# Reordering around the gate projection's first units and the memory attention: weight sums, norm turn, emits, the deferred aside and a min-reduction dependency

A Trainium2 kernel in Tile, reviewed for correctness before it was run.

## The reference

~~~python
import jax, jax.numpy as jnp
from jax import lax
import numpy as np
D_MODEL = 1024
BATCH = 1
SEQ = 1024
DEPTH = 1
MEM_LEN = 256
CHUNK = 128
SG_GROUPS = 8
SG_GROUP_DIM = 64
SG_WIDTH = SG_GROUPS * SG_GROUP_DIM
MLA_HEADS = 8
MLA_NOPE = 64
MLA_ROPE = 32
MLA_V = 64
MLA_QK = MLA_NOPE + MLA_ROPE
MLA_Q_RANK = 384
MLA_KV_RANK = 256
MLA_WIDTH = MLA_HEADS * MLA_V
MEM_HEADS = 4
MEM_HEAD_DIM = 128
MEM_WIDTH = MEM_HEADS * MEM_HEAD_DIM
N_BRANCH = 3
D_FF = 2816
ROPE_BASE = 10000.0
EPS = 1e-6
Q_BLOCK = 128
NEG = -1e30
COL_U = 0
COL_V = COL_U + SG_WIDTH
COL_CQ = COL_V + SG_WIDTH
COL_CKV = COL_CQ + MLA_Q_RANK
COL_KR = COL_CKV + MLA_KV_RANK
COL_QM = COL_KR + MLA_ROPE
COL_GATE = COL_QM + MEM_WIDTH
IN_COLS = COL_GATE + N_BRANCH * D_MODEL
kernel_name = "hybrid_gated_sgu_mla_memxattn_macaron"
def rmsnorm(x, g):
    xf = x.astype(jnp.float32)
    y = xf * lax.rsqrt(jnp.mean(xf * xf, axis=-1, keepdims=True) + EPS)
    return (y * g.astype(jnp.float32)).astype(x.dtype)
def layernorm(x, g, b):
    xf = x.astype(jnp.float32)
    mu = jnp.mean(xf, axis=-1, keepdims=True)
    xc = xf - mu
    y = xc * lax.rsqrt(jnp.mean(xc * xc, axis=-1, keepdims=True) + EPS)
    return (y * g.astype(jnp.float32) + b.astype(jnp.float32)).astype(x.dtype)
def rope(x, positions):
    half = x.shape[-1] // 2
    inv = ROPE_BASE ** (-jnp.arange(half, dtype=jnp.float32) / half)
    ang = positions.astype(jnp.float32)[:, :, None] * inv
    cos = jnp.cos(ang)[:, :, None, :]
    sin = jnp.sin(ang)[:, :, None, :]
    x1 = x[..., :half].astype(jnp.float32)
    x2 = x[..., half:].astype(jnp.float32)
    return jnp.concatenate([x1 * cos - x2 * sin, x2 * cos + x1 * sin], axis=-1).astype(x.dtype)
def swiglu(x, w_gu, w_down):
    g, u = jnp.split(x @ w_gu, 2, axis=-1)
    return (jax.nn.silu(g) * u) @ w_down
def spatial_gating(u, v, ln_g, ln_b, w_s, b_s):
    B, S, _ = v.shape
    nc = S // CHUNK
    v = layernorm(v, ln_g, ln_b).reshape(B, nc, CHUNK, SG_GROUPS, SG_GROUP_DIM)
    causal = jnp.tril(jnp.ones((CHUNK, CHUNK), dtype=bool))
    w = jnp.where(causal[None], w_s, jnp.zeros_like(w_s))
    mixed = jnp.einsum('gts,bcsgd->bctgd', w, v) + b_s.T[None, None, :, :, None]
    return u * mixed.reshape(B, S, SG_WIDTH)
def causal_block_attention(q, k, v):
    B, S, H, Dqk = q.shape
    Dv = v.shape[-1]
    nb = S // Q_BLOCK
    scale = Dqk ** -0.5
    qb = q.reshape(B, nb, Q_BLOCK, H, Dqk).transpose(1, 0, 2, 3, 4)
    kpos = jnp.arange(S)
    def one_block(args):
        i, qi = args
        s = jnp.einsum('bqhd,bkhd->bhqk', qi, k).astype(jnp.float32) * scale
        qpos = i * Q_BLOCK + jnp.arange(Q_BLOCK)
        mask = kpos[None, :] <= qpos[:, None]
        s = jnp.where(mask[None, None], s, NEG)
        p = jax.nn.softmax(s, axis=-1)
        return jnp.einsum('bhqk,bkhd->bqhd', p.astype(v.dtype), v)
    out = lax.map(one_block, (jnp.arange(nb), qb))
    return out.transpose(1, 0, 2, 3, 4).reshape(B, S, H * Dv)
def mla(c_q, c_kv, k_rope, positions, cq_norm, w_uq, ckv_norm, w_ukv, q_norm, k_norm):
    B, S, _ = c_q.shape
    q = (rmsnorm(c_q, cq_norm) @ w_uq).reshape(B, S, MLA_HEADS, MLA_QK)
    q = rmsnorm(q, q_norm)
    q = jnp.concatenate([q[..., :MLA_NOPE], rope(q[..., MLA_NOPE:], positions)], axis=-1)
    kv = (rmsnorm(c_kv, ckv_norm) @ w_ukv).reshape(B, S, MLA_HEADS, MLA_NOPE + MLA_V)
    k_nope, v = kv[..., :MLA_NOPE], kv[..., MLA_NOPE:]
    k_pe = jnp.broadcast_to(k_rope[:, :, None, :], (B, S, MLA_HEADS, MLA_ROPE))
    k = rmsnorm(jnp.concatenate([k_nope, k_pe], axis=-1), k_norm)
    k = jnp.concatenate([k[..., :MLA_NOPE], rope(k[..., MLA_NOPE:], positions)], axis=-1)
    return causal_block_attention(q, k, v)
def memory_attention(q_m, mem, mem_norm, w_kv, q_norm, k_norm):
    B, S, _ = q_m.shape
    q = rmsnorm(q_m.reshape(B, S, MEM_HEADS, MEM_HEAD_DIM), q_norm)
    kv = rmsnorm(mem, mem_norm) @ w_kv
    M = mem.shape[1]
    k = rmsnorm(kv[..., :MEM_WIDTH].reshape(B, M, MEM_HEADS, MEM_HEAD_DIM), k_norm)
    v = kv[..., MEM_WIDTH:].reshape(B, M, MEM_HEADS, MEM_HEAD_DIM)
    s = jnp.einsum('bshd,bmhd->bhsm', q, k).astype(jnp.float32) * (MEM_HEAD_DIM ** -0.5)
    p = jax.nn.softmax(s, axis=-1)
    return jnp.einsum('bhsm,bmhd->bshd', p.astype(v.dtype), v).reshape(B, S, MEM_WIDTH)
def setup_inputs(seed: int = 0) -> dict:
    key = jax.random.key(seed)
    ks = iter(jax.random.split(key, 40))
    def nrm(shape, scale):
        return jax.random.normal(next(ks), shape, jnp.float32) * scale
    def gain(n):
        return 1.0 + nrm((DEPTH, n), 0.05)
    L = DEPTH
    d = D_MODEL
    x = nrm((BATCH, SEQ, d), 1.0)
    mem = nrm((BATCH, MEM_LEN, d), 1.0)
    offset = jax.random.randint(next(ks), (BATCH, 1), 0, 1024, dtype=jnp.int32)
    positions = offset + jnp.arange(SEQ, dtype=jnp.int32)[None, :]
    return {
        "x": x,
        "mem": mem,
        "positions": positions,
        "ffn1_norm": gain(d),
        "ffn1_w_gu": nrm((L, d, 2 * D_FF), d ** -0.5),
        "ffn1_w_down": nrm((L, D_FF, d), D_FF ** -0.5),
        "mix_norm": gain(d),
        "w_in": nrm((L, d, IN_COLS), d ** -0.5),
        "b_gate": nrm((L, N_BRANCH * d), 0.02),
        "sg_ln_g": gain(SG_WIDTH),
        "sg_ln_b": nrm((L, SG_WIDTH), 0.02),
        "sg_w": nrm((L, SG_GROUPS, CHUNK, CHUNK), 0.5 * CHUNK ** -0.5),
        "sg_b": 1.0 + nrm((L, SG_GROUPS, CHUNK), 0.1),
        "mla_cq_norm": gain(MLA_Q_RANK),
        "mla_w_uq": nrm((L, MLA_Q_RANK, MLA_HEADS * MLA_QK), MLA_Q_RANK ** -0.5),
        "mla_ckv_norm": gain(MLA_KV_RANK),
        "mla_w_ukv": nrm((L, MLA_KV_RANK, MLA_HEADS * (MLA_NOPE + MLA_V)), MLA_KV_RANK ** -0.5),
        "mla_q_norm": gain(MLA_QK),
        "mla_k_norm": gain(MLA_QK),
        "mem_norm": gain(d),
        "mem_w_kv": nrm((L, d, 2 * MEM_WIDTH), d ** -0.5),
        "mem_q_norm": gain(MEM_HEAD_DIM),
        "mem_k_norm": gain(MEM_HEAD_DIM),
        "w_branch_a": nrm((L, SG_WIDTH, d), SG_WIDTH ** -0.5),
        "w_branch_b": nrm((L, MLA_WIDTH, d), MLA_WIDTH ** -0.5),
        "w_branch_c": nrm((L, MEM_WIDTH, d), MEM_WIDTH ** -0.5),
        "w_out": nrm((L, d, d), d ** -0.5),
        "ffn2_norm": gain(d),
        "ffn2_w_gu": nrm((L, d, 2 * D_FF), d ** -0.5),
        "ffn2_w_down": nrm((L, D_FF, d), D_FF ** -0.5),
    }
def reference(x, mem, positions, ffn1_norm, ffn1_w_gu, ffn1_w_down, mix_norm, w_in, b_gate,
              sg_ln_g, sg_ln_b, sg_w, sg_b, mla_cq_norm, mla_w_uq, mla_ckv_norm, mla_w_ukv,
              mla_q_norm, mla_k_norm, mem_norm, mem_w_kv, mem_q_norm, mem_k_norm,
              w_branch_a, w_branch_b, w_branch_c, w_out, ffn2_norm, ffn2_w_gu, ffn2_w_down):
    B, S, _ = x.shape
    for l in range(DEPTH):
        x = x + 0.5 * swiglu(rmsnorm(x, ffn1_norm[l]), ffn1_w_gu[l], ffn1_w_down[l])
        h = rmsnorm(x, mix_norm[l])
        z = h @ w_in[l]
        u = jax.nn.gelu(z[..., COL_U:COL_V], approximate=False)
        v = jax.nn.gelu(z[..., COL_V:COL_CQ], approximate=False)
        y_a = spatial_gating(u, v, sg_ln_g[l], sg_ln_b[l], sg_w[l], sg_b[l])
        y_b = mla(z[..., COL_CQ:COL_CKV], z[..., COL_CKV:COL_KR], z[..., COL_KR:COL_QM], positions,
                  mla_cq_norm[l], mla_w_uq[l], mla_ckv_norm[l], mla_w_ukv[l],
                  mla_q_norm[l], mla_k_norm[l])
        y_c = memory_attention(z[..., COL_QM:COL_GATE], mem, mem_norm[l], mem_w_kv[l],
                               mem_q_norm[l], mem_k_norm[l])
        gates = jax.nn.sigmoid(z[..., COL_GATE:] + b_gate[l]).reshape(B, S, N_BRANCH, D_MODEL)
        merged = (gates[:, :, 0] * (y_a @ w_branch_a[l])
                  + gates[:, :, 1] * (y_b @ w_branch_b[l])
                  + gates[:, :, 2] * (y_c @ w_branch_c[l]))
        x = x + merged @ w_out[l]
        x = x + 0.5 * swiglu(rmsnorm(x, ffn2_norm[l]), ffn2_w_gu[l], ffn2_w_down[l])
    return x
_drawn_inputs = setup_inputs
def setup_inputs(seed=0):
    import zlib
    import numpy as np
    out = dict(_drawn_inputs(seed))
    spreads = {}
    factors = {'ffn1_norm': 2.752,
     'b_gate': 8.0,
     'sg_ln_g': 53.845,
     'sg_ln_b': 200.0,
     'mla_cq_norm': 8.0,
     'mla_ckv_norm': 8.0,
     'mla_q_norm': 8.0,
     'mla_k_norm': 8.0,
     'mem_norm': 8.0,
     'mem_q_norm': 8.0,
     'mem_k_norm': 8.0,
     'ffn2_norm': 3.354,
     'sg_b': 8.0}
    for name, (base, spread) in spreads.items():
        noise = np.random.default_rng([zlib.crc32(name.encode()), seed]).standard_normal(out[name].shape)
        drawn = base * np.exp(spread * noise) if base else spread * noise
        out[name] = __import__('jax').numpy.asarray(drawn.astype(out[name].dtype))
    for name, factor in factors.items():
        out[name] = (out[name] * factor).astype(out[name].dtype)
    return out
~~~

## The kernel before

This version passed the check below.

Parts that the change does not touch are left out, as marked.

~~~python
from contextlib import ExitStack, nullcontext
import concourse.bass as bass
import concourse.tile as tile
from concourse import mybir
from concourse._compat import with_exitstack
from concourse.masks import make_identity
F32 = mybir.dt.float32
F32R = mybir.dt.float32r
BF16 = mybir.dt.bfloat16
I32 = mybir.dt.int32
ACT = mybir.ActivationFunctionType
ALU = mybir.AluOpType
AXX = mybir.AxisListType.X
P = 128
D = 1024
S = 1024
DT = D // P
NT = S // P
F = 2816
FT = F // P
SGW = 512
SGG = 8
H = 8
NOPE = 64
ROPE = 32
QK = NOPE + ROPE
VD = 64
QR = 384
KVR = 256
MH = 4
MD = 128
ML = 256
EPS = 1e-6
NEG = -1e30
MAGIC = 1.5 * 2.0**23
ZQ = 3 * DT
ZU = ZQ + MH
ZC = ZU + SGW // P
ZB = ZC + 2
LW = KVR + ROPE + P
RW = (LW + SGW) // 2
RSQRT = 1573622528.0
class Kernel:
    def __init__(self, ctx, tc, a, out):
        self.tc, self.nc, self.a, self.out, self.last, self.hold, self.queue = tc, tc.nc, a, out, None, None, None
        pool = lambda name, bufs=1, **k: ctx.enter_context(tc.tile_pool(name=name, bufs=bufs, **k))
# ... lines 47 to 54 left out
    def h4(self, dt=F32):
        return self.hp.tile([P, 2, 512], dt, name="h4", tag="h", bufs=16)
# ... lines 57 to 59 left out
    def x4(self, dt=F32):
        return self.xp.tile([P, 2, 512], dt, name="x4", tag="x", bufs=10)
    def split_pair(self, room=None):
        return tuple((room or self.x4)(F32R).rearrange("p a w -> p (a w)") for _ in range(2))
    def raw(self):
        return self.wp.tile([P, D], F32, name="raw", tag="raw", bufs=3)
    def wide(self, tag):
        return self.wp.tile([P, D], F32R, name=tag, tag=tag, bufs=5)
    def row(self):
        return self.tp.tile([P, 512], F32, name="t", tag="t", bufs=6)
    def fetch(self, src, rooms=()):
        n, width = src.shape[1:]
        per, rooms = D // width, list(rooms)
# ... lines 73 to 92 left out
    def mm(self):
        return self.pm.tile([P, 2, 512], F32, name="mm", tag="mm", bufs=2)
    def single(self):
        return self.pm.tile([P, 512], F32, name="one", tag="one", bufs=4)
    def banks(self, name):
        return self.tc.tile_pool(name=name, bufs=1, space=bass.MemoryType.PSUM)
    def bank(self):
        return self.ps.tile([P, 512], F32, name="bank", tag="b", bufs=4)
# ... lines 101 to 119 left out
    def rsqrt_steps(self, v, n):
        nc = self.nc
        t = lambda dt, nm: self.small.tile([P, n], dt, name=nm, tag=nm)
# ... lines 123 to 137 left out
    def rms_steps(self, ss, n, width):
        v = self.small.tile([P, n], F32, name="rms_v", tag="rms_v")
# ... lines 140 to 152 left out
    def stat(self, nm, n):
        return self.small.tile([P, n], F32, name=nm, tag=nm)
    def bcast_row(self, pool, name, src, n, **k):
        t = pool.tile([P, n], F32, name=name, **k)
        self.nc.sync.dma_start(t, src.partition_broadcast(P))
        return t
    def constants(self):
        nc, const = self.nc, self.const
        self.ident = const.tile([P, P], F32, name="ident")
        make_identity(nc, self.ident)
        self.ones = const.tile([P, 1], F32, name="ones")
        nc.gpsimd.memset(self.ones, 1.0)
        warm = const.tile([P, 1], F32, name="warm")
# ... lines 166 to 170 left out
    def causal_mask(self, const):
        nc = self.nc
        ncols = NT * P
        self.mask = const.tile([P, ncols], F32, name="mask")
# ... lines 175 to 179 left out
    def late_constants(self):
        nc, a, const = self.nc, self.a, self.const
        def load(name, shape):
            t = const.tile(shape, F32, name="c_" + name)
# ... lines 184 to 191 left out
        self.gq_m = const.tile([P, 1], F32, name="gq_m")
        nc.gpsimd.tensor_scalar(self.gq_m, self.mq_g, -MD ** -0.5, None, op0=ALU.mult)
        self.pick = const.tile([P, 2], F32, name="pick")
# ... lines 195 to 199 left out
        for n in ("q", "k"):
            g = const.tile([QK, 1], F32, name=f"g_ev_{n}")
# ... lines 202 to 204 left out
            rope_g[n] = const.tile([P, ROPE], F32, name=f"rope_g_{n}")
            nc.sync.dma_start(rope_g[n], a[f"mla_{n}_norm"][NOPE:].partition_broadcast(P))
        pos = const.tile([P, NT], I32, name="pos_i")
        nc.sync.dma_start(pos, a["positions"])
        inv = const.tile([P, ROPE // 2], F32, name="inv")
# ... lines 210 to 212 left out
    def rope_tables(self, rope_g, pos_i, inv):
# ... lines 214 to 216 left out
        self.rope = {q: [const.tile([P, NT, half], F32, name=f"rope_{q}{i}") for i in range(4)] for q in ("q", "k")}
# ... lines 218 to 221 left out
        pos = const.tile([P, NT], F32, name="pos")
# ... lines 223 to 329 left out
    def after(self, i, first):
        self.tc.add_manual_dep(
# ... lines 332 to 348 left out
    def qkv(self, lat, asides, p1):
# ... lines 350 to 354 left out
        T = 2
        with tc.tile_pool(name="qkvp", bufs=1) as p:
            for i0 in range(0, NT, 2):
                k = p.tile([P, T, H, QK], F32, name="k", bufs=2)
                q = (p1 if i0 % 4 else p).tile([P, T, H, QK], F32, name="q")
# ... lines 360 to 457 left out
    def layer_norm(self, v, mark):
        nc = self.nc
        st = self.small.tile([P, 2, 6], F32, name="bn", tag="bn")
        mv = self.small.tile([P, 2, 2], F32, name="mv", tag="mv")
# ... lines 462 to 470 left out
    def sgu(self, rows, p, sink, aside):
        nc, a, tc = self.nc, self.a, self.tc
        v8 = lambda tag, hf, dt=F32R: (p if hf else self.pv).tile([P, 4, SGW], dt, name=tag)
# ... lines 474 to 541 left out
    def squares(self, srcs):
# ... lines 543 to 551 left out
        yield ts[0]
    def rounded(self, src, dst, scaled=None):
        nc = self.nc
        hi, lo = self.wide("whi"), self.wide("wlo")
# ... lines 556 to 559 left out
        yield
        if scaled:
            scaled(x)
        self.split(hi, lo, x)
        for d, t in zip(dst, (hi, lo)):
# ... lines 565 to 572 left out
    def weight_jobs(self):
        self.wkv = self.dram.tile([2, 4, 2, P, D], F32, name="wkv")
        jobs = [self.rounded(self.a["mem_w_kv"][g][:, 2 * c:2 * c + 2], self.wkv[g, c])
                for g in range(2) for c in range(4)]
        self.wqs = self.dram.tile([3, 2, P, H * QK], F32, name="wqs")
        self.wks = self.dram.tile([2, 2, P, D], F32, name="wks")
        self.wss = self.dram.tile([2, P, D], F32, name="wss")
# ... lines 580 to 595 left out
    def row_jobs(self):
        self.mrows = self.dram.tile([2, 2, P, D], F32, name="mrows")
        def scaled(n):
            def f(x):
                scale = self.norm_scale(self.m_r)
# ... lines 601 to 605 left out
            return f
        return [self.rounded(self.a["mem"][:, 4 * n:4 * n + 4], self.mrows[n], scaled(n)) for n in range(2)]
    def mem_squares(self):
        return self.squares([[(slice(0, P), self.a["mem"][:, 4 * n:4 * n + 4])] for n in range(2)])
    def mem_root(self, t):
# ... lines 611 to 613 left out
        self.m_r = self.const.tile([P, ML // P], F32, name="m_r")
# ... lines 615 to 618 left out
    def query_roots(self, pair, t):
# ... lines 620 to 623 left out
        if pair == 0:
            self.mq_r, self.mq_nr = (
                self.const.tile([P, NT * MH], F32, name=n).rearrange("p (t h) -> p t h", h=MH) for n in ("mq_r", "mq_nr"))
# ... lines 627 to 631 left out
    def latent_sums(self, t):
        self.cq_s = self.const.tile([P, NT], F32, name="cq_s")
        self.nc.vector.tensor_copy(self.cq_s, self.token_sums(t))
    def mem_rows(self):
        views = lambda ts: [t[:, i].rearrange("p (c m) -> p c m", m=ML)[:, c]
                            for t in ts for i in range(2) for c in range(2)]
        ts = [[self.h4(F32R) for _ in range(2)] for _ in range(2)]
        for t, src in zip(ts, self.mrows):
            for x, y in zip(t, src):
                self.nc.sync.dma_start(x.bitcast(F32).rearrange("p a w -> p (a w)"), y)
        return [views([t[i] for t in ts]) for i in range(2)]
    def mem_kv(self, mt, w):
# ... lines 644 to 651 left out
        ps = product(w + self.mem_weights(0, [None], 3))
        x = self.h4().rearrange("p a (h d) -> p a h d", h=MH)
        self.head_norm(x, [ps[:, 0], ps[:, 1]])
        kt, vv = (tuple(self.h4(F32R) for _ in range(2)) for _ in range(2))
        kt = tuple(t.rearrange("p a (b m) -> p (a b) m", b=2) for t in kt)
        w = self.mem_weights(1, [None] * 4)
# ... lines 658 to 664 left out
        yield
        self.split(vv[0], vv[1], ps)
        yield kt, vv
    def mem_weights(self, g, rooms, c0=0):
        out = []
        for c, room in enumerate(rooms):
            ts = room() if room else (self.wide("whi"), self.wide("wlo"))
            for t, src in zip(ts, self.wkv[g, c0 + c]):
                i = self.nc.sync.dma_start(t.bitcast(F32), src)
                if not room:
                    self.after(i, self.vd_mark)
            out += [tuple(t[:, i * 512:i * 512 + 512] for t in ts) for i in range(2)]
        return out
    def mem_queries(self, qs, half, first):
        c = slice(half * 512, half * 512 + 512)
        for ts, src in zip(qs, self.mq):
            for t, x in zip(ts, src):
                self.after(self.nc.sync.dma_start(t[:, c].bitcast(F32), x[:, c]), first)
    def mem_attention(self, qt, rooms, kt, vv, filler, after, aside):
        nc = self.nc
        r, nr = self.mq_r, self.mq_nr
        st = {}
        def scores(i, k):
            t = 2 * i + k
            sc = self.mm().rearrange("p a (b m) -> p (a b) m", b=2)
            for hh in range(MH):
                last = self.last
                first = self.mm3(
                    sc[:, hh], tuple(x[:, t * P:(t + 1) * P] for x in qt[hh]), tuple(x[:, hh] for x in kt),
                    True, True)
                if i == hh == 0:
                    self.after(first, last)
            mx = self.stat("m_mx", MH)
            nc.vector.tensor_reduce(mx, sc, axis=AXX, op=ALU.min)
            nc.vector.tensor_tensor(mx, mx, r[:, t], op=ALU.mult)
            pr = rooms[t % len(rooms)]
            sm = self.stat("m_sm", MH)
            for hh in range(MH):
                nc.scalar.activation(
                    pr[:, hh], sc[:, hh], ACT.Exp, bias=mx[:, hh:hh + 1], scale=nr[:, t, hh:hh + 1],
                    accum_out=sm[:, hh:hh + 1])
            rs = self.stat("m_rs", MH)
            nc.vector.reciprocal(rs, sm)
            nc.gpsimd.tensor_tensor(pr, pr, rs.unsqueeze(2).to_broadcast([P, MH, ML]), op=ALU.mult)
            st[i, k] = pr
        def turn(i, k):
            if k == 0:
                st[i] = [tuple(self.wide(n).rearrange("p (h q) -> p h q", h=MH) for n in ("whi", "wlo")) for _ in range(2)]
            pr = st.pop((i, k))
            for m in range(2):
                self.to_feature4(
                    tuple(t[:, :, k * P:(k + 1) * P] for t in st[i][m]),
                    [pr[:, hh, m * P:(m + 1) * P] for hh in range(MH)])
        def value(i):
            pt = st.pop(i)
            for pair in range(MH // 2):
                o = self.bank().rearrange("p (b q) -> p b q", b=2)
                for hh in (2 * pair, 2 * pair + 1):
                    for m in range(2):
                        s = tuple(t[:, m, hh * MD:(hh + 1) * MD] for t in vv)
                        self.mm3(o[:, hh % 2], s, tuple(t[:, hh] for t in pt[m]), m == 0, m == 1)
                for hh in (2 * pair, 2 * pair + 1):
                    self.split(*(t[:, 2 * i * P:2 * (i + 1) * P] for t in yt[hh]), o[:, hh % 2])
        S, T, V = scores, turn, value
        R = lambda: aside(behind=self.last)
        F = lambda: next(filler, None)
        Q = lambda half: self.mem_queries(qt, half, self.sig_mark)
        def A():
            self.hold = after
            F()
            self.hold = None
        yt = [self.split_pair(self.h4) for _ in range(MH)]
        for f, *x in (
                (A,), (A,), (Q, 0), (S, 0, 0), (A,), (Q, 1), (R,), (S, 0, 1), (F,), (F,), (T, 0, 0), (S, 1, 0), (F,), (T, 0, 1), (S, 1, 1),
                (F,), (V, 0), (F,), (T, 1, 0), (S, 2, 0), (F,), (T, 1, 1), (S, 2, 1), (F,), (V, 1), (F,), (T, 2, 0),
                (S, 3, 0), (F,), (T, 2, 1), (S, 3, 1), (F,), (V, 2), (F,), (T, 3, 0), (F,), (T, 3, 1), (F,), (V, 3)):
            f(*x)
        for _ in filler:
            pass
        return yt
    def to_feature4(self, dst, srcs):
        b = self.bank().rearrange("p (c t) -> p c t", c=4)
        for k, s in enumerate(srcs):
            self.nc.tensor.transpose(b[:, k], s, self.ident)
        self.split(dst[0], dst[1], b)
    def attention(self):
        nc, tc = self.nc, self.tc
        scale = QK ** -0.5
        vv = [self.h4(F32R).rearrange("p a (x s d) -> p (a x) s d", s=2, d=VD) for _ in range(NT)]
        for i in range(0, NT, 2):
            raw = self.raw().rearrange("p (t d) -> p t d", t=2)
            nc.sync.dma_start(raw, self.vd[:, i:i + 2])
            for t in range(2):
                v = vv[i + t]
                for o in range(2):
                    src = raw[:, t].rearrange("p (x o d) -> p x o d", o=2, d=VD)[:, :, o]
                    d = v.rearrange("p (x o) s d -> p x o s d", o=2)[:, :, o]
                    self.split(d[:, :, o], d[:, :, 1 - o], src)
        yt, st, qkt, pair, ysum, inv = [], {}, {}, {}, {}, {}
        with tc.tile_pool(name="att", bufs=1) as p:
            self.causal_mask(p)
# ... lines 766 to 768 left out
            def prepare(h):
                if h % 2 == 0:
                    for d, n in ((self.qd, "aq"), (self.kd, "ak")):
                        pair[n] = p.tile([P, NT, 2 * QK], F32, name=n, bufs=1)
                        nc.sync.dma_start(pair[n], d[h // 2])
                    yt.append(self.split_pair())
                qkt[h] = [tuple(x[:QK] for x in self.split_pair(self.h4)) for _ in range(2)]
                for i in range(0, NT, 4):
                    for n, dst in (("k", qkt[h][1]), ("q", qkt[h][0])):
# ... lines 778 to 782 left out
            def scores(h, j):
                qt, kt = qkt[h]
                prs = []
                if h % 2 == 0 and j == 0:
                    inv[h // 2] = self.small.tile([P, 2, NT], F32, name="a_rs", tag="a_rs")
                rs = inv[h // 2][:, h % 2, 2 * j:2 * j + 2]
                mx, = (self.stat(x, 2) for x in ("a_mx",))
                ns = []
                for t in range(2):
                    i = 2 * j + t
                    n = {0: 256, 4: 768}.get(i, (i + 1) * P)
                    sc = self.mm().rearrange("p a b -> p (a b)")
                    for c0 in range(0, n, 512):
                        c = slice(c0, min(n, c0 + 512))
                        self.mm3(
                            sc[:, c], tuple(x[:, i * P:(i + 1) * P] for x in qt),
                            tuple(x[:, c] for x in kt), True, True)
                    pr = p.tile([P, (i + 1) * P], F32, name=f"pr{i}", bufs=1)
                    m, m0 = (i + 1) * P, (NT - 1 - i) * P
                    nc.vector.tensor_tensor_reduce(
                        out=pr[:, :m], in0=sc[:, :m], in1=self.mask[:, m0:m0 + m], scale=1.0, scalar=-NEG,
                        op0=ALU.add, op1=ALU.min, accum_out=mx[:, t:t + 1])
                    ns.append(m)
                    prs.append(pr)
                for t, (pr, n) in enumerate(zip(prs, ns)):
                    nc.scalar.activation(
                        pr[:, :n], pr[:, :n], ACT.Exp, bias=mx[:, t:t + 1], scale=-1.0, accum_out=rs[:, t:t + 1])
                st[h, j] = prs
            def turn(h, j):
                prs, out = st[h, j], []
                for c in range(j + 1):
                    if c % 2 == 0:
# ... lines 815 to 828 left out
                    out += [(kk, tuple(x[:, s * 2 * P:(s + 1) * 2 * P] for x in dst)) for s, kk in enumerate(order)]
                st[h, j] = out
            def value(h, j):
                o = self.bank()[:, :2 * P]
                pts = st.pop((h, j))
                for n, (kk, pt) in enumerate(pts):
                    w = vv[kk][:, h].rearrange("p s d -> p (s d)")
# ... lines 836 to 839 left out
                if h % 2 == 0 and j % 2 == 0:
                    ysum[h // 2, j // 2] = p.tile([P, 4 * P], F32, name="ysum", bufs=3)
# ... lines 842 to 845 left out
                if h % 2 and j % 2:
                    b = self.bank()
                    w = self.row()
                    rs = self.small.tile([P, 2, 4], F32, name="a_inv", tag="a_inv")
# ... lines 850 to 865 left out
            for n in range(len(steps) + 2):
# ... lines 867 to 873 left out
                if 0 <= n - 1 < len(steps):
                    turn(*steps[n - 1])
                if n >= 2:
                    value(*steps[n - 2])
        return yt
    def mixer(self, lat):
        nc, tc, a = self.nc, self.tc, self.a
        dt = lambda shape, n: self.dram.tile(shape, F32, name=n)
# ... lines 882 to 885 left out
        def asides():
            lat.turn(1)
            self.mem_t = self.mem_rows()
            yield
            pair = lambda: self.split_pair(self.h4)
            self.mem_w = self.mem_weights(0, [pair] * 3)
            yield
# ... lines 893 to 898 left out
        with tc.tile_pool(name="pv", bufs=1) as self.pv:
# ... lines 900 to 904 left out
            with tc.tile_pool(name="q1", bufs=1) as p1:
                last = self.qkv(lat, asides(), p1)
                with tc.tile_pool(name="sgu", bufs=1) as p:
                    yc = self.sgu(lat.v, p, sink_a, last)
        each = [(d, f) for d in range(DT) for f in range(2)]
        first = [(d, f) for f in range(2) for d in range(4)]
        self.branch_pairs(2, yc, md, self.x4, first + each[8:], sink_c)
        yb = self.attention()
        merged = [self.hrows() for _ in range(2)]
# ... lines 914 to 916 left out
    def project(self, merged, norm, sink):
        nc, a = self.nc, self.a
        tasks = []
        for half in range(2):
            for c in range(DT):
# ... lines 922 to 929 left out
                if tasks:
                    tasks.pop(0)()
            tasks = norm.first() if half == 0 else tasks
        for t in tasks:
# ... lines 934 to 941 left out
    def run(self):
        nc, tc, a = self.nc, self.tc, self.a
        x1d, x2d = (self.dram.tile([2, DT // 2, P, 2, 512], F32, name=n) for n in ("x1d", "x2d"))
# ... lines 945 to 951 left out
        with tc.tile_pool(name="f1", bufs=1) as fp, self.banks("f1ps") as self.pm:
            self.constants()
            g_ffn1 = self.const.tile([P, DT], F32, name="g_ffn1")
# ... lines 955 to 963 left out
            norm = OpNorm(self, rows, lambda: self.g_mix)
            gates = Gates(self, a["w_gate"], fp, norm)
            def sink(half, c):
                add = norm.square(half, c)
                keep(x1d, rows, half, c)
                return add
            def root():
                norm.root(0)
            def turn():
                norm.turn(0)
                scale = self.row()
                nc.scalar.copy(scale, norm.s[0])
                norm.s[0] = scale
            do = lambda f, *x: lambda: f(*x)
            sums = []
            def step(n):
                if not sums:
                    sums.append(gates.sum_steps(1))
                for _ in range(n):
                    next(sums[0], None)
            E = mybir.EngineType
            with tc.manual_schedule(engines={E.PE, E.SP, E.DVE, E.Activation}):
                ffn.down(
                    rows, lambda half, p: from_input(rows, half, p), sink,
                    {(5, 2): [do(norm.tokens, 0), root], (5, 3): [turn]},
                    {(1, 0): [do(gates.first, 0)], (1, 4): [do(gates.sums, 0)],
                     (5, 3): [do(norm.high, 0), do(norm.low, 0)], (5, 4): [do(norm.apart, 0), do(gates.first, 1)],
                     (5, 5): [do(norm.high, 1)], (6, 0): [do(norm.low, 1)], (6, 1): [do(norm.apart, 1)],
                     (6, 2): [do(gates.turned, 0, "t", self.h4)], (6, 3): [do(step, 2)],
                     (6, 4): [do(gates.turned, 0, "a"), do(step, 3)]},
                    late)
                gates.units(
                    (0, 1), {0: gates.w0[0], 1: {}}, ([(1, "t")], [(0, "a")]),
                    [lambda: None, do(gates.fetch, 2, [self.x4, gates.w4])], third=(2, [self.x4, gates.w4], ()))
            latents = gates.run()
            self.sig, self.z, self.mq = gates.z, gates.z, gates.q
        with self.banks("mixps") as self.pm:
            merged = self.mixer(latents)
        with tc.tile_pool(name="f2", bufs=1) as fp, self.banks("f2ps") as self.pm:
            rows = Rows(self)
            for half in range(2):
                for p in range(DT // 2):
                    nc.sync.dma_start(rows.take(half, p), x1d[half, p])
            norm = OpNorm(self, rows, lambda: self.g_ffn2)
            ffn = SwiGLU(self, a["ffn2_w_gu"], a["ffn2_w_down"], fp, norm, 2)
            for f in range(2):
                ffn.fetch(f, [ffn.w4] * 4)
            self.project(merged, norm, lambda half, c: keep(x2d, norm.t, half, c))
            E = mybir.EngineType
            with tc.manual_schedule(engines={E.PE, E.DVE, E.Activation}):
                ffn.units(
                    (0, 1), (), ([(0, "a")], [(1, "a")]),
                    [lambda: None, lambda: ffn.fetch(2, [self.x4] * 2)],
                    turn=5, third=(2, None, [lambda: ffn.spill(0, ffn.w4, nc.vector)]), count=2)
            ffn.up(3)
            rows = Rows(self)
# ... lines 1020 to 1023 left out
class Rows:
    def __init__(self, k):
        self.k, self.t = k, {}
    def take(self, half, p):
        self.t[half, p] = t = self.k.x4()
        return t
    def __call__(self, half, c):
        return self.t[half, c // 2][:, c % 2]
class OpNorm:
    def __init__(self, k, rows, gain, scaled=False):
        self.k, self.x, self.t, self.gain, self.scaled = k, rows, rows, gain, scaled
        self.acc, self.r, self.s, self.op, self.rows = {}, {}, {}, {}, {}
        self.more = []
    def feed(self, half, c):
        self.square(half, c)()
    def square(self, half, c):
# ... lines 1040 to 1047 left out
        def keep():
            self.more.append(sq)
        add.keep = keep
        return add
    def tokens(self, half):
        k = self.k
        more, self.more = self.more, []
        self.s[half] = k.token_sums(self.acc.pop(half), late=k.last is not None, more=more)
    def root(self, half):
        self.r[half] = self.k.rms(self.s[half], 4, D)
    def sums(self, half):
        self.tokens(half)
        self.root(half)
    def turn(self, half):
        k = self.k
        self.s[half] = k.norm_scale(self.r[half], late=k.last is not None)
    def norm(self, half, p):
        t, s, v = self.t.t[half, p], self.s[half], self.k.nc.vector
        if self.scaled:
            v.tensor_tensor(t, t, s.unsqueeze(1).to_broadcast([P, 2, 512]), op=ALU.mult)
            return t
# ... lines 1069 to 1075 left out
    def put_later(self, name, p, src, room=None):
        k = self.k
        hi, lo = ((room or k.h4)(F32R) for _ in range(2))
        self.op.setdefault(name, {})[p] = (hi, lo)
        return k.split_later(hi, lo, src)
    def first(self):
        return [lambda: self.sums(0), lambda: self.turn(0), lambda: self.part(0), lambda: self.part(1)]
    def high(self, p):
        self.rows[p] = [self.norm(0, 2 + p)]
    def low(self, p):
        b12 = self.norm(0, p)
        self.k.nc.vector.tensor_tensor(b12, self.rows[p][0], b12, op=ALU.subtract)
        self.rows[p].append(b12)
    def apart(self, p):
        for name, x in zip(("b22", "t3"), self.rows.pop(p)):
            self.put(name, p, x)
    def part(self, p):
# ... lines 1093 to 1107 left out
class Seven:
# ... lines 1109 to 1111 left out
    def w4(self, dt=F32):
        return self.pool.tile([P, 2, 512], dt, name="w4", tag="w4", bufs=11)
    def raw(self):
        return self.k.raw().rearrange("p (a w) -> p a w", a=2)
    def fetch(self, f, rooms=None):
        t = [room() for room in rooms or [self.k.x4] * 4]
        for p in range(2):
            self.nc.sync.dma_start(t[p], self.w[f][:, 2 * p:2 * p + 2])
# ... lines 1120 to 1123 left out
    def sum_steps(self, f, rooms=None, order="3241"):
        self.quad[f] += [room() for room in (rooms or [self.k.x4] * 2)[:4 - len(self.quad[f])]]
        (a1, a2, sa, sb), v = self.quad[f], self.nc.vector
        a11, a12, a22, a21 = a1[:, 0], a1[:, 1], a2[:, 0], a2[:, 1]
# ... lines 1128 to 1130 left out
        for n, x in enumerate(order):
            d, p, q, op = of[x]
            i = v.tensor_tensor(d, p, q, op=op)
            if n == 0 and self.mark is not None:
                self.k.after(i, self.mark)
            yield
    def weights(self, f, part, room=None):
# ... lines 1138 to 1140 left out
    def weights_later(self, f, part, room=None):
        k, q = self.k, self.quad[f]
        src, names = {
            "a": (q[0], ("a11", "a12")), "s": (q[2:3], ("s2", "s1")), "t": (q[3:], ("s3", "s4")),
            "l": (q[1][:, :1], ("a22",))}[part]
        src, n = src[0] if part in "st" else src, len(names)
        hi, lo = (room(F32R) if room else k.wide(x).rearrange("p (a w) -> p a w", a=2) for x in ("whi", "wlo"))
        hi, lo = hi[:, :n], lo[:, :n]
# ... lines 1149 to 1156 left out
    def unit(self, f):
        for _ in self.unit_steps(f):
            pass
    def unit_steps(self, f, after=False):
        k, nc = self.k, self.nc
        w = self.made.pop(f, {})
        if not w:
            self.sums(f)
            w |= self.weights(f, "a")
        if "s2" not in w:
            w |= self.weights(f, "s")
        a, x, y = (k.single(), k.single(), k.bank()) if after else (k.bank(), k.single(), k.single())
        self.product(a, w, "a11", "b11")
        p1 = k.row()
        nc.scalar.copy(p1, a)
        if after:
            d, low = self.weights_later(f, "t")
        yield
# ... lines 1175 to 1177 left out
        yield
        if after:
            low()
            w |= d
        else:
            w |= self.weights(f, "t")
            while self.extra:
                self.extra.pop(0)()
        self.product(a, w, "a12", "b21", False)
        self.emit(f, 0, 1, None, a)
        self.product(x, w, "s1", "t1", False)
        v2 = k.row()
# ... lines 1190 to 1193 left out
        self.product(y, w, "s3", "t3")
        self.emit(f, 1, 0, v2, y)
        self.product(x, w, "s4", "b22", False)
        then = self.emit(f, 0, 0, p1, x)
        self.product(y, w, "a22", "t4", False)
        if then:
            then()
        self.emit(f, 1, 1, v1, y)
    def units(self, fs, w=(), fill=((), ()), asides=(), turn=6, third=None, count=3):
        k, nc, norm = self.k, self.nc, self.norm
# ... lines 1204 to 1206 left out
        def more(u, part):
            if names[part] not in w[u]:
                w[u] = {**w[u], **self.weights(u, part)}
        for u in fs:
            if u not in w:
                self.sums(u)
                w[u] = self.weights(u, "t")
        f, g = fs
        for u in fs:
            x[u], y[u] = ((k.single if u == f else k.bank)() for _ in range(2))
        known = 1 in norm.r
        for n, (u, (out, s, t), j) in enumerate(
                (u, p, j) for u in fs for p in ((y[u], "s3", "t3"), (x[u], "s4", "b22")) for j in range(4)):
            self.product(out, w[u], s, t, js=(j,))
            if n == count and not known:
# ... lines 1222 to 1225 left out
                for p in fill[1]:
                    more(*p)
            if n == turn and not known:
                norm.turn(1)
        def aside():
            if asides:
                asides.pop(0)()
        def put(name, src, room=None):
            for p in range(2):
# ... lines 1235 to 1242 left out
        put("b21", b21)
        for u in fs:
            a[u] = k.single()
            self.product(a[u], w[u], "a11", "b11")
        t2 = [norm.t2(p) for p in range(2)]
        for u in fs:
            p1[u] = k.row()
            nc.scalar.copy(p1[u], a[u])
            if u == f:
                more(f, "s")
        put("t2", t2, self.w4)
        aside()
        for u in fs:
            self.product(a[u], w[u], "a12", "b21", False)
        more(g, "s")
        t1 = [norm.t1(p) for p in range(2)]
        low1 = [norm.put_later("t1", p, t1[p], self.w4) for p in range(2)]
        low1[0]()
        for u in fs:
            d, low[u] = self.weights_later(u, "l")
            w[u] = {**w[u], **d}
        f3, rooms, amid = third
        self.made[f3], low3 = self.weights_later(f3, "a")
        for u in fs:
            self.emit(u, 0, 1, None, a[u])
        for u in fs:
            z[u] = k.bank()
            self.product(z[u], w[u], "s2", "t2")
        t4 = []
        for p, u in enumerate(fs):
            v1[u] = k.row()
            self.add(v1[u], p1[u], z[u])
            if p == 0:
                low1[1]()
            self.product(z[u], w[u], "s1", "t1", False)
            t4.append(norm.put_later("t4", p, norm.t4(p), k.x4))
        for p, u in enumerate(fs):
            low[u]()
            t4[p]()
            self.mark = self.add(p1[u], p1[u], z[u])
            self.emit(u, 1, 0, p1[u], y[u])
        for u in fs:
            self.product(y[u], w[u], "a22", "t4", False)
        low3()
        steps = self.sum_steps(f3, rooms, "3214")
        for _ in range(3):
            next(steps)
        d, low3 = self.weights_later(f3, "s")
        self.made[f3] |= d
        for _ in steps:
            pass
        then = [self.emit(f, 0, 0, p1[f], x[f], p1[f])]
        low3()
        then.append(self.emit(g, 0, 0, p1[g], x[g], p1[g]))
        steps = self.unit_steps(f3, True)
        next(steps)
        for t in then:
            if t:
                t()
        self.emit(f, 1, 1, v1[f], y[f])
        next(steps)
        self.emit(g, 1, 1, v1[g], y[g])
        next(steps)
        for u in fs:
            del self.quad[u]
        for t in amid:
# ... lines 1309 to 1311 left out
class Gates(Seven):
    def __init__(self, k, w, pool, norm):
        super().__init__(k, w, pool, norm)
        self.z = [k.dram.tile([P, 2, 512], F32, name=f"gate{i}") for i in range(ZB)]
        self.q = k.dram.tile([MH, 2, P, S], F32, name="mq")
        self.cq = k.dram.tile([2, 2, P, S], F32, name="cq")
        self.o, self.w0, self.rw, self.later = {}, {}, {}, []
    def first(self, f):
        x4, w4, raw = self.k.x4, self.w4, self.raw
        self.fetch(f, ([raw, raw, raw, x4], [w4, w4, x4, x4])[f])
    def turned(self, f, part, room=None):
        self.w0.setdefault(f, {}).update(self.weights(f, part, room))
    def emit(self, f, i, half, row, ps, into=None):
        k, n = self.k, 2 * f + i
        if n not in self.o:
            self.o[n] = [(self.w4 if n == 3 else self.raw)(), 0]
        o = self.o[n]
        d = o[0][:, half]
# ... lines 1330 to 1339 left out
        if o[1] == 2:
            t = self.o.pop(n)[0]
            self.nc.sync.dma_start(self.z[n], t)
            if ZQ <= n < ZU:
                self.later.append(lambda: self.parts(self.q[n - ZQ], t, k.gq_m))
            elif n >= ZC:
                self.later.append(lambda: self.parts(self.cq[n - ZC], t, k.g_cq[:, n - ZC:n - ZC + 1]))
    def parts(self, dst, t, gain):
        k = self.k
# ... lines 1349 to 1352 left out
    def run(self):
        k, norm, x4, w4 = self.k, self.norm, self.k.x4, self.w4
        units = [3, 4, ZQ // 2, 5, 6, ZQ // 2 + 1, 7, 8, ZC // 2, *range(9, ZQ // 2), ZU // 2, ZU // 2 + 1]
        rows, pairs, got = k.mem_squares(), [k.query_squares(self.z, p) for p in range(2)], []
# ... lines 1357 to 1360 left out
        E = mybir.EngineType
        with k.tc.manual_schedule(engines={E.PE}):
            for n, f in enumerate(units):
                self.fetch(f, [x4] * 4 if n % 2 == 0 else [x4, w4, x4, w4])
                last = f == units[-1]
                if last:
                    self.row_weights(range(5), [w4, x4, x4, x4, x4])
                self.extra += self.later[:1] + [lambda x=x: got.append(next(x)) for x in jobs.get(n, ())]
                del self.later[:1]
                steps = self.unit_steps(f)
                next(steps)
                if n in sums:
                    sums[n](got.pop())
                if last:
                    for _ in range(2):
                        next(steps)
                    self.row_weights(range(5, 8), [w4, w4, x4])
                for _ in steps:
                    pass
# ... lines 1380 to 1470 left out
class Latents:
    def __init__(self, k, src):
        self.k, self.src, self.v, self.xs, self.scaled = k, src, {}, {}, {}
        self.krs, self.cs = (k.const.tile([P, NT], F32, name=n) for n in ("krs", "cs"))
        self.eps = k.const.tile([P, 2, NT], F32, name="eps")
# ... lines 1476 to 1501 left out
    def load(self):
        k = self.k
        self.cq = [k.split_pair() for _ in range(2)]
        for ts, src in zip(self.cq, self.src):
            for t, x in zip(ts, src):
                k.nc.sync.dma_start(t.bitcast(F32), x)
    def turn(self, half, bank=None):
        k, xs = self.k, self.xs.pop(half)
        if half == 0:
# ... lines 1511 to 1517 left out
class SwiGLU(Seven):
    KT = FT // 2
    def __init__(self, k, w_gu, w_down, pool, norm, n):
        super().__init__(k, w_gu, pool, norm)
        self.w_down, self.hid = w_down, {}
        self.td = {
            i: k.dram.tile([P, self.KT, 512], F32, name=f"td{i}_{n}")
# ... lines 1525 to 1529 left out
    def gate(self, f, col, sg):
        h = self.hid[f][:, col]
        self.nc.vector.tensor_tensor(h, h, sg, op=ALU.mult)
    def emit(self, f, i, half, row, ps, into=None):
        silu = lambda out, x: self.nc.scalar.activation(out, x, ACT.Silu)
        h = self.hidden(f)[:, 1 - half]
# ... lines 1536 to 1684 left out
    def down(self, rows, load, sink, pre={}, post={}, aside=iter(())):
# ... lines 1686 to 1702 left out
        for n in range(len(loops)):
            for s in range(len(steps)):
                acts[n, s] = []
        def fetch(n, s):
            js = steps[s]
            for i in loops[n][2]:
# ... lines 1709 to 1766 left out
        def acc(c, half, b):
            nc.vector.scalar_tensor_tensor(x(half, c), in0=b, scalar=0.5, in1=x(half, c), op0=ALU.mult, op1=ALU.add)
        def plan(n, per, *fs):
            fs = [lambda c=c, f=f: f(c) for c in range(4) for f in fs]
            for i, f in enumerate(fs):
# ... lines 1772 to 1866 left out
def kernel(**inputs):
# ... lines 1868 to 1874 left out
    for name, arr in layout(inputs).items():
        arrays[f"in_{name}_dram"] = arr
        aps[name] = nc.dram_tensor(
            f"in_{name}_dram", arr.shape, _mybir.dt.from_np(arr.dtype), kind="ExternalInput"
        ).ap()
    out = nc.dram_tensor("out_0_dram", (DT, P, S), F32, kind="ExternalOutput").ap()
# ... lines 1881 to 1885 left out
~~~

## The change

The change retimes work so that the tensor engine waits less, with the arithmetic unchanged. At the end of the first feed-forward block, the first two weight sums of gate unit 1 move ahead of the split of unit 0's `"t"` weights. The paired units turn the norm one product earlier and emit their first quadrant after the `s2`/`s1` products. In the memory attention, each row-minimum is ordered behind the previous block's scaling, and the deferred aside runs after the last scores instead of near the start.

~~~diff
--- before.py
+++ after.py
@@ -682,9 +682,9 @@
                 self.after(self.nc.sync.dma_start(t[:, c].bitcast(F32), x[:, c]), first)
     def mem_attention(self, qt, rooms, kt, vv, filler, after, aside):
         nc = self.nc
         r, nr = self.mq_r, self.mq_nr
-        st = {}
+        st, scaled = {}, []
         def scores(i, k):
             t = 2 * i + k
             sc = self.mm().rearrange("p a (b m) -> p (a b) m", b=2)
             for hh in range(MH):
@@ -694,10 +694,12 @@
                     True, True)
                 if i == hh == 0:
                     self.after(first, last)
             mx = self.stat("m_mx", MH)
-            nc.vector.tensor_reduce(mx, sc, axis=AXX, op=ALU.min)
-            nc.vector.tensor_tensor(mx, mx, r[:, t], op=ALU.mult)
+            m = nc.vector.tensor_reduce(mx, sc, axis=AXX, op=ALU.min)
+            if scaled:
+                self.after(m, scaled.pop())
+            scaled.append(nc.vector.tensor_tensor(mx, mx, r[:, t], op=ALU.mult))
             pr = rooms[t % len(rooms)]
             sm = self.stat("m_sm", MH)
             for hh in range(MH):
                 nc.scalar.activation(
@@ -734,11 +736,11 @@
             F()
             self.hold = None
         yt = [self.split_pair(self.h4) for _ in range(MH)]
         for f, *x in (
-                (A,), (A,), (Q, 0), (S, 0, 0), (A,), (Q, 1), (R,), (S, 0, 1), (F,), (F,), (T, 0, 0), (S, 1, 0), (F,), (T, 0, 1), (S, 1, 1),
+                (A,), (A,), (Q, 0), (S, 0, 0), (A,), (Q, 1), (S, 0, 1), (F,), (F,), (T, 0, 0), (S, 1, 0), (F,), (T, 0, 1), (S, 1, 1),
                 (F,), (V, 0), (F,), (T, 1, 0), (S, 2, 0), (F,), (T, 1, 1), (S, 2, 1), (F,), (V, 1), (F,), (T, 2, 0),
-                (S, 3, 0), (F,), (T, 2, 1), (S, 3, 1), (F,), (V, 2), (F,), (T, 3, 0), (F,), (T, 3, 1), (F,), (V, 3)):
+                (S, 3, 0), (F,), (T, 2, 1), (S, 3, 1), (R,), (F,), (V, 2), (F,), (T, 3, 0), (F,), (T, 3, 1), (F,), (V, 3)):
             f(*x)
         for _ in filler:
             pass
         return yt
@@ -988,14 +990,14 @@
                     {(5, 2): [do(norm.tokens, 0), root], (5, 3): [turn]},
                     {(1, 0): [do(gates.first, 0)], (1, 4): [do(gates.sums, 0)],
                      (5, 3): [do(norm.high, 0), do(norm.low, 0)], (5, 4): [do(norm.apart, 0), do(gates.first, 1)],
                      (5, 5): [do(norm.high, 1)], (6, 0): [do(norm.low, 1)], (6, 1): [do(norm.apart, 1)],
-                     (6, 2): [do(gates.turned, 0, "t", self.h4)], (6, 3): [do(step, 2)],
+                     (6, 2): [do(step, 2), do(gates.turned, 0, "t", self.h4)],
                      (6, 4): [do(gates.turned, 0, "a"), do(step, 3)]},
                     late)
                 gates.units(
                     (0, 1), {0: gates.w0[0], 1: {}}, ([(1, "t")], [(0, "a")]),
-                    [lambda: None, do(gates.fetch, 2, [self.x4, gates.w4])], third=(2, [self.x4, gates.w4], ()))
+                    [lambda: None, do(gates.fetch, 2, [self.x4, gates.w4])], turn=5, third=(2, [self.x4, gates.w4], ()))
             latents = gates.run()
             self.sig, self.z, self.mq = gates.z, gates.z, gates.q
         with self.banks("mixps") as self.pm:
             merged = self.mixer(latents)
@@ -1263,10 +1265,8 @@
             w[u] = {**w[u], **d}
         f3, rooms, amid = third
         self.made[f3], low3 = self.weights_later(f3, "a")
         for u in fs:
-            self.emit(u, 0, 1, None, a[u])
-        for u in fs:
             z[u] = k.bank()
             self.product(z[u], w[u], "s2", "t2")
         t4 = []
         for p, u in enumerate(fs):
@@ -1275,8 +1275,10 @@
             if p == 0:
                 low1[1]()
             self.product(z[u], w[u], "s1", "t1", False)
             t4.append(norm.put_later("t4", p, norm.t4(p), k.x4))
+        for u in fs:
+            self.emit(u, 0, 1, None, a[u])
         for p, u in enumerate(fs):
             low[u]()
             t4[p]()
             self.mark = self.add(p1[u], p1[u], z[u])
~~~

## The check

The check is the build for the chip, then a run in the instruction-level simulator with its race detector on. The run must end, and the outputs must be finite and agree with the reference within bounds. The ways it can end:

A. it passes
B. a data race: two accesses to the same memory (SBUF, PSUM or DRAM) that nothing orders, a PSUM bank conflict among them
C. a semaphore race: a wait that different increments can meet, or an increment or clear that is not ordered with a wait and can change what the wait sees
D. deadlock or hang: instructions wait on each other for ever, whether the build finds the cycle, the simulator stops, or the run times out
E. NaN or inf turns up in an output or on the way
F. wrong values: finite, but they differ from the reference by more than the check allows
G. a read of memory that was never written or still holds another tile's data, or an access out of bounds
H. the build refuses the kernel: no space, an operand or instruction that the hardware rules do not allow, or a check of the builder such as low-precision accumulation
I. the chip stops the program with an error

## The review, before the run

**Arithmetic.** No operand, shape or dtype changes. Only trace order and one added dependency change, so the questions are slots, banks and cycles.

**Reduction dependency.** `self.after(m, scaled.pop())` makes a reduce follow a multiply traced earlier on the same engine. The list holds at most one entry and is popped before the append. The edge only points backwards in trace order. Safe.

**Aside moved behind S(3,1).** `R` still runs once, before `mem_attention` returns and before `attention()` reads `self.qd`. The counts of `A`, `F`, `S`, `T` and `V` are unchanged. Whatever tiles the aside reads stay held longer, and `behind=self.last` now names a later matmul. If the filler needs one of those slots, a cycle is possible. The bodies are not shown, so this stays a moderate doubt.

**Emits moved in `units`.** The PSUM tiles are `x[f]`, `y[f]`, `a[f]`, `a[g]` in the four `one` banks and `x[g]`, `y[g]`, `z[f]`, `z[g]` in the four `b` banks. The `z` tiles do not wait for `a`, so holding `a` longer costs no bank. The output tiles from `raw` are still first written after `quad[0][0]` and `quad[0][2]` have been split. Safe.

**`turn=5`.** The turn still follows the point `n == count` (3), and `y[g]` is not written until product 8. Safe.

**`step(2)` before `turned(0, "t")`.** This place deserves the least trust. It runs under `manual_schedule(engines={E.PE, E.SP, E.DVE, E.Activation})`, so VectorE keeps trace order.

Count the `x` tag, which has `bufs=10`:
- `Rows.take` uses `x4`: two halves by four pairs gives 8 tiles. `acc` updates them, and `high`/`low`/`apart` appear to normalise half 0 in place. `units` still needs them for `t2`, `t1` and `t4`, so none is free here. By loop 6 every quadrant should have been loaded for earlier accumulations.
- `gates.first(0)` takes `[raw, raw, raw, x4]`. `gates.sums(0)` at (1, 4) wrote `quad[0][3]`, which makes 9.
- `gates.first(1)` takes `[w4, w4, x4, x4]`. Both sum tiles of unit 1 are `x4`, and each gets a slot at its first write.

`sum_steps(1)` uses order `"3241"`. Its first step writes s3 into `quad[1][3]`, which is tile 10. Its second step writes s2 into `quad[1][2]`, since `weights_later` maps `"s2"` to `q[2:3]` and `"s3"` to `q[3:]`. That is tile 11.

The only tile about to be released is `quad[0][3]`. Its last reader is `turned(0, "t", self.h4)`, where part `"t"` reads `q[3:]`. That split almost certainly uses VectorE for the low part, if it works like `split`, which also takes PSUM sources, which the Trainium skill's PSUM page says GpSimd cannot read.

Before the change, the split ran at (6, 2) and freed the slot, then `step(2)` ran at (6, 3), for 8 + 2 = 10. Now the second subtraction waits for a slot that only a later VectorE instruction releases, and the manual order forbids that one from passing. This is a cycle, found at build.

Two hidden facts could rescue it: a row pair of half 1 loaded only after (6, 2), or a split that does not use VectorE. The first is unlikely, because half 0 is already summed at (5, 2) and the remaining products only finish half 1.

**Races and stale reads.** Tile derives the waits from accesses, and the moves remove no tracked dependency. Values should be unchanged if it builds.

Chances: A 15%, B 1%, C 1%, D 78%, E 0.5%, F 1%, G 1%, H 2%, I 0.5%.

Forecast: D

## The result

The version deadlocked.

~~~text
DeadlockException: Deadlock detected!
Tile x4_4917 (needed by I-5068, InstTensorTensor from kernel.py::1135) is waiting for a slot of tag 'x' of pool 'xp' (bufs=10); all of that tag's slots are held by x4_3675, x4_3720, x4_3742, x4_3788, x4_3832, x4_3876, x4_3931, x4_3957, x4_4004, x4_4918.
If the tiles on a line above must be live at the same time, raise bufs= for their tag or give some of them another tag.
  line 1883, in kernel: with _tile.TileContext(nc, schedule_with_timeline_sim=True) as tc:
~~~

## The repair

A later version passed the same check. Against the failing version:

~~~diff
--- before.py
+++ after.py
@@ -985,19 +985,19 @@
                     next(sums[0], None)
             E = mybir.EngineType
             with tc.manual_schedule(engines={E.PE, E.SP, E.DVE, E.Activation}):
                 ffn.down(
                     rows, lambda half, p: from_input(rows, half, p), sink,
                     {(5, 2): [do(norm.tokens, 0), root], (5, 3): [turn]},
                     {(1, 0): [do(gates.first, 0)], (1, 4): [do(gates.sums, 0)],
                      (5, 3): [do(norm.high, 0), do(norm.low, 0)], (5, 4): [do(norm.apart, 0), do(gates.first, 1)],
                      (5, 5): [do(norm.high, 1)], (6, 0): [do(norm.low, 1)], (6, 1): [do(norm.apart, 1)],
-                     (6, 2): [do(step, 2), do(gates.turned, 0, "t", self.h4)],
+                     (6, 2): [do(gates.turned, 0, "t", self.h4)], (6, 3): [do(step, 1)],
                      (6, 4): [do(gates.turned, 0, "a"), do(step, 3)]},
                     late)
                 gates.units(
                     (0, 1), {0: gates.w0[0], 1: {}}, ([(1, "t")], [(0, "a")]),
                     [lambda: None, do(gates.fetch, 2, [self.x4, gates.w4])], turn=5, third=(2, [self.x4, gates.w4], ()))
             latents = gates.run()
             self.sig, self.z, self.mq = gates.z, gates.z, gates.q
         with self.banks("mixps") as self.pm:
             merged = self.mixer(latents)
~~~

## Why

**Where the tool stops.** Line 1135 is `i = v.tensor_tensor(d, p, q, op=op)` in `sum_steps`. `x4_4917` needs an eleventh slot of tag `x`, which has `bufs=10`.

The failing version starts the sums of unit 1 in this action:

`(6, 2): [do(step, 2), do(gates.turned, 0, "t", self.h4)],`

**The count of tag `x`.**
- `Rows.take` draws from `x4`, two halves by four pairs, which is 8. `gates.units` still calls `norm.t2`, `norm.t1` and `norm.t4`, which appear to read these rows; their bodies are left out.
- `gates.first(0)` uses `[raw, raw, raw, x4]`. Its last tile, `quad[0][3]`, was written by the sums at (1, 4), which makes 9.
- `gates.first(1)` uses `[w4, w4, x4, x4]`. `fetch` loads only the first two tiles, so the two `x4` tiles take a slot at their first write, in `sum_steps`.

`step` passes the default order `"3241"`, and `weights_later` places s3 in `q[3:]` and s2 in `q[2:3]`. The first step writes `quad[1][3]`, tile 10. The second writes `quad[1][2]`, tile 11.

The message fits. `x4_4918`, the later of two adjacent names, already holds a slot, while `x4_4917` waits. The other nine holders agree with eight rows plus `quad[0][3]`. The listing does not say which name is which.

**Waiter and holder in code order.** The waiter is the second `tensor_tensor` of `step(2)`, first in the action list. The holder is `quad[0][3]`. The work that reads it for the last time is `gates.turned(0, "t", self.h4)`, since part `"t"` reads `q[3:]`. It stands second in the list, after the waiter.

That instruction waits for the read to release the slot. The read stands behind it, and `manual_schedule` covers DVE, so the scheduler may not bring a read on VectorE forward. The rows do not help: the nine older holders in the message match them and `quad[0][3]`, and their readers in `units` come later still.

**The repair.** It restores `(6, 2): [do(gates.turned, 0, "t", self.h4)]` and moves the first sum to `(6, 3): [do(step, 1)]`. `quad[0][3]` is read before unit 1's sums begin. Its slot is free again, and s3 and s2 become the ninth and tenth tiles.

This cures the cycle: at most ten tiles are live, with `bufs=10` unchanged. The four sums are all still issued, one at (6, 3) and three at (6, 4).

The order is enough here; the smaller first step is not needed for it. The version before the change ran `turned` at (6, 2) and `step(2)` at (6, 3) and passed. It did so ahead of `turned(0, "a")`, which reads a `raw` tile in any case. `step(2)` at (6, 3) together with the other new lines was not run.

**Lines with nothing to do with it.** The repair keeps `turn=5`, the emits moved in `units`, the moved `(R,)` and the `scaled` dependency, and it passes. None of them causes the deadlock.

**Not settled.** The bodies of `split`, `split_later` and `weights` are left out. The engine on which the blocked read of `quad[0][3]` sits is therefore inferred. VectorE fits, because the waiter is a VectorE instruction and that engine's order is fixed.

## On a chip

The build raises the exception, so no program reaches a chip. If the same order were issued with real waits and the split ran on VectorE, the engine would hang: the Trainium skill's PSUM page says VectorE's queue is strict FIFO, so the read that frees the slot could not pass the waiting `tensor_tensor`. That the split runs on VectorE is inferred, not shown.

## The review in hindsight

The review named the letter and the mechanism. The step that decided it was counting tag `x` by first write instead of by `tile()` call: "8 + 2 = 10" with the split first, and an eleventh tile with `step(2)` first. Reading the order `"3241"` against `weights_later` also told it that s3 would get the tenth slot and s2 would wait, which agrees with the names in the tool's message.

One link was inferred. The split "almost certainly uses VectorE" was argued from PSUM sources that GpSimd cannot read. That rules out GpSimd for a PSUM source; it does not by itself rule out ScalarE, which can read PSUM too, and the body of `split` is not shown. The run bears out the cycle without showing that engine. The review kept this open as one of "Two hidden facts" that could rescue the version.

Its moderate doubt about the aside moved behind S(3,1) did not come true. That move stays in the repaired version, which passes.

## What to carry to other kernels

When an action moves earlier under a manual schedule, count the live tiles of each tag at the new place, taking each slot at the tile's first write. If the moved action needs a slot when all are held, find the final reader of the tile that must give one up and check that neither it nor the work it waits for stands behind the moved action in an engine's fixed order. Two actions with no data in common can still be ordered by a shared tag, so swapping them inside one list can close a cycle.
